# A change to a kernel

A Trainium2 kernel in Tile for eight cores. Each change is traced through the code before it is run; then its result is given, and at the end why.

## The inputs

From the reference program:

~~~python
D_MODEL = 1024
BATCH = 1
SEQ = 256
DEPTH = 2
HEAD_DIM = 64
HEADS_A = 8
HEADS_B = 8
HEADS_C = 8
WIDTH = HEADS_A * HEAD_DIM
N_BRANCH = 3
ROPE_DIM = HEAD_DIM // 4
ROPE_THETA = 500000.0
MOBA_BLOCK = 256
MOBA_TOPK = 3
MOBA_Q_CHUNK = 32
IDX_HEADS = 8
IDX_DIM = 64
DSA_TOPK_MAX = 256
Q_BLOCK = 128
RMS_EPS = 1e-6
SECTION_SIZES = (
    WIDTH, WIDTH, WIDTH, WIDTH,
    WIDTH, WIDTH, WIDTH, WIDTH,
    WIDTH, WIDTH, WIDTH, WIDTH,
    IDX_HEADS * IDX_DIM, IDX_DIM, IDX_HEADS,
    HEADS_C,
    N_BRANCH * D_MODEL,
)
D_IN = sum(SECTION_SIZES)
SPLIT_POINTS = tuple(int(v) for v in np.cumsum(SECTION_SIZES)[:-1])
kernel_name = "hybrid_moba_dsa_fox_gated_trunk"
_drawn_inputs = setup_float32
def setup_float32(seed: int = 0) -> dict:
    key = jax.random.key(0)
    ks = jax.random.split(key, 8)
    x = jax.random.normal(ks[0], (BATCH, SEQ, D_MODEL), jnp.float32)
    norm_gain = 1.0 + 0.05 * jax.random.normal(ks[1], (DEPTH, D_MODEL), jnp.float32)
    w_in = jax.random.normal(ks[2], (DEPTH, D_MODEL, D_IN), jnp.float32) * D_MODEL ** -0.5
    forget_bias = 3.0 + 0.5 * jax.random.normal(ks[3], (DEPTH, HEADS_C), jnp.float32)
    w_branch = jax.random.normal(ks[4], (DEPTH, N_BRANCH, WIDTH, D_MODEL), jnp.float32) * WIDTH ** -0.5
    w_out = jax.random.normal(ks[5], (DEPTH, D_MODEL, D_MODEL), jnp.float32) * (0.5 * D_MODEL ** -0.5)
    final_gain = 1.0 + 0.05 * jax.random.normal(ks[6], (D_MODEL,), jnp.float32)
    return {"x": x, "norm_gain": norm_gain, "w_in": w_in, "forget_bias": forget_bias,
            "w_branch": w_branch, "w_out": w_out, "final_gain": final_gain}
def setup_float32(seed=0):
    import zlib
    import numpy as np
    out = dict(_drawn_inputs(seed))
    spreads = {}
    factors = {'norm_gain': 4.025}
    for name, (base, spread) in spreads.items():
        noise = np.random.default_rng([zlib.crc32(name.encode()), seed]).standard_normal(out[name].shape)
        drawn = base * np.exp(spread * noise) if base else spread * noise
        out[name] = __import__('jax').numpy.asarray(drawn.astype(out[name].dtype))
    for name, factor in factors.items():
        out[name] = (out[name] * factor).astype(out[name].dtype)
    return out
def setup_inputs():
    return {k: jnp.asarray(v).astype(jnp.bfloat16) for k, v in setup_float32(0).items()}
~~~

## The kernel

This version passes the check below. Parts that the changes do not touch are left out, as marked.

~~~python
import math
import numpy as np
import ml_dtypes
import concourse.bass as bass
import concourse.tile as tile
from concourse import mybir
from concourse.masks import make_identity
F32 = mybir.dt.float32
BF = mybir.dt.bfloat16
F16 = mybir.dt.float16
ALU = mybir.AluOpType
ACT = mybir.ActivationFunctionType
AX = mybir.AxisListType
NEG = -1.0e30
MARK = -3.0e38
EPS = 1e-6
def input_shard_spec():
    c8 = ("core_a", "core_b", "hbm")
    return {
        "w_branch": (None, None, None, c8),
        "w_out": (None, None, c8),
        "forget_bias": (None, c8),
        "final_gain": (c8,),
    }
def _tables():
# ... lines 26 to 29 left out
    C = np.ones((64, 256), np.float32)
    S = np.zeros((64, 256), np.float32)
# ... lines 32 to 44 left out
    Z = np.zeros((128, 144), np.float32)
# ... lines 46 to 56 left out
def kernel(tc, ins, outs):
    with tc.manual_schedule():
        _kernel(tc, ins, outs)
def _kernel(tc, ins, outs):
    nc = tc.nc
    out = outs[0]
    V, A, PE, G = nc.vector, nc.scalar, nc.tensor, nc.gpsimd
# ... lines 64 to 72 left out
    RS = 0.125 ** 0.5
    from contextlib import ExitStack
    from itertools import chain
    with ExitStack() as es:
# ... lines 77 to 79 left out
        tmp = es.enter_context(tc.sbuf_pool(name="tmp", bufs=3))
        pj = es.enter_context(tc.psum_pool(name="ps", bufs=2))
        pa = es.enter_context(tc.psum_pool(name="pa", bufs=4))
        pn = es.enter_context(tc.psum_pool(name="ps2", bufs=2))
        g16 = cst.tile([8, 128], BF, name="g16")
        nc.scalar.dma_start(out=g16[:], in_=ins["norm_gain"][0].rearrange("(k p) -> k p", p=128))
        eye = cst.tile([128, 128], BF, name="eye")
        make_identity(nc, eye[:])
        xn = sb.tile([128, 2, 1024], BF, name="xn")
        for j in range(2):
            nc.sync.dma_start(out=xn[:, j, :], in_=x_in[128 * j:128 * j + 128, :])
        fc = cst.tile([128, 273], F32, name="fc")
        bfc = cst.tile([128, 8, 128], BF, name="bfc")
        I1, I2 = bfc[:, 0, :], bfc[:, 0:2, :].rearrange("p a b -> p (a b)")
        BQ, BT = bfc[:, 2, :], bfc[:, 3, :]
        TRI = bfc[:, 4, :]
        TRIF = bfc[:, 4:6, :].rearrange("p a b -> p (a b)")
        FUL = bfc[:, 5, :]
        NEGI = bfc[:, 6, :]
        PERM = bfc[:, 7, :]
        I32, ONE1 = fc[:, 0:128], fc[:, 272:273]
        rope = cst.tile([128, 512], F32, name="rope")
# ... lines 102 to 105 left out
        KI, WI, FI, MG = 6656, 6720, 6728, 6736
        WT, WN, WM, WB, WO = [], [], [], [], []
        own = {}
        def weights(l):
            WT.append(wp.tile([128, 8, 4, 128], BF, name=f"wt{l}"))
            WN.append(wp.tile([128, 8, 386], BF, name=f"wn{l}"))
            WM.append(wp.tile([128, 8, 3, 128], BF, name=f"wm{l}"))
            WB.append(wp.tile([128, 3, 4, 128], BF, name=f"wb{l}"))
            WO.append(wp.tile([128, 8, 128], BF, name=f"wo{l}"))
# ... lines 115 to 118 left out
        def load(dst, src, gate=False):
            if gate:
                G.memset(dst if len(dst.shape) == 2 else dst[:, 0], 0.0)
            nc.sync.dma_start(out=dst, in_=src)
        def sect(l, off, n, dyn=True):
            W = w_in[l].rearrange("(k p) c -> p k c", p=128)
            return W[:, :, bass.ds(pid * n + off, n)] if dyn else W[:, :, off:off + n]
        def load_a(l, gate=False):
            load(WT[l][:, :, 0, 0:64], sect(l, offs["qi"], 64), gate)
            if l:
                load(WT[l][:, :, 0, 64:128], sect(l, KI, 64, False))
        def load_c(l, gate=False):
            load(WT[l][:, :, 1, 0:64], sect(l, offs["qC"], 64), gate)
            load(WT[l][:, :, 1, 64:128], sect(l, offs["kC"], 64))
        def load_wf(l):
            with nc.allow_non_contiguous_dma("two columns"):
                load(WN[l][:, :, 192:193], sect(l, WI, 1))
                load(WN[l][:, :, 193:194], sect(l, FI, 1))
        def load_qk(l, t, gate=False):
            for h, c in enumerate("AB"):
                load(WT[l][:, :, 2 + t, 64 * h:64 * h + 64], sect(l, offs["qk"[t] + c], 64), gate and h == 0)
        def load_vg(l, lo, hi, gate=False):
            for n in range(lo, hi):
                c = 64 * n + 2 * (n // 3)
                load(WN[l][:, :, c:c + 64], sect(l, offs["vg"[n // 3] + "ABC"[n % 3]], 64), gate and n == lo)
        def load_m(l, n, gate=False):
            load(WM[l][:, :, n, :], sect(l, MG + 1024 * n, 128), gate)
        def load_b(l, gate=False):
            load(WB[l][:], w_br[l].rearrange("n (p a) c -> p n a c", a=4), gate)
        def load_o(l, gate=False):
            load(WO[l][:], w_o[l].rearrange("(k p) c -> p k c", p=128), gate)
# ... lines 150 to 158 left out
        own["fb"] = cst.tile([128, 2], BF, name="fb")
        with nc.allow_non_contiguous_dma("tiny"):
            load(own["fb"][:], ins["forget_bias"].rearrange("l o -> o l").to_broadcast([128, 2]))
        own["cz"] = cst.tile([80, 256], F32, name="cz")
# ... lines 163 to 166 left out
        def load_small():
            own["xo"] = sb.tile([128, 2, 128], BF, name="xo")
            load(own["xo"][:], x_in[:, bass.ds(pid * 128, 128)].rearrange("(j p) d -> p j d", p=128))
            with nc.allow_non_contiguous_dma("tiny"):
                own["g1"] = cst.tile([128, 1], BF, name="g1")
                load(own["g1"][:], ins["norm_gain"][1:2, bass.ds(pid * 128, 128)].rearrange("o p -> p o"))
                own["fg"] = cst.tile([128, 128], BF, name="fg")
                load(own["fg"][:], ins["final_gain"].rearrange("(o p) -> o p", o=1).to_broadcast([128, 128]))
        D = {}
        shared = []
        def dst(name, shape, dt):
            D[name] = sb.tile(shape, dt, name="d_" + name)
            shared.append(D[name][:])
        for l in range(2):
            dst(f"qi{l}", [128, 2, 2, 8, 16], F16)
            dst(f"w{l}", [128, 2], F32)
            dst(f"mk{l}", [128, 3, 128], BF)
            for n in "ACB":
                dst(f"o{n}{l}", [128, 8 if l == 0 else 4, 256], F16)
        for j in range(2):
            for n in ("mg0", "ml0", "mg1", "fx"):
                dst(f"{n}{j}", [128, 8, 128], F16)
            D[f"fs{j}"] = sb.tile([128, 9], F32, name=f"d_fs{j}")
            shared.append(D[f"fs{j}"][:, 0:8])
        dst("xh", [128, 8, 256], F16)
        dst("xl", [128, 8, 256], F16)
        dst("ss", [8, 256], F32)
        nsem = len(shared) + 2
        with tc.collective(replica_groups=groups, shared_outs=shared, sems=nsem) as cc:
            sems = dict(zip([*D.keys(), "xh1", "xl1"], cc.sems))
            def send(name, src, half=None, **kw):
                d = D[name][:, 0:8] if name[:2] == "fs" else D[name][:] if half is None else D[name][:, :, 128 * half:128 * half + 128]
                sem = sems[name + "1" if half else name]
                inc = cc.remote_dma_broadcast_einops(d, src, remote_sem=sem, **kw)
                cc.wait_inc(sem, inc, acquire=[d])
            mhalf = cst.tile([128, 2], F32, name="mhalf")
            G.memset(mhalf[:], -0.5)
            thr = cst.tile([80, 1], F32, name="thr")
# ... lines 205 to 207 left out
            hb = cst.tile([48, 64], F32, name="hb")
            G.memset(hb[:], 0.0)
            VHs = []
            for l in range(2):
                VH = sb.tile([128, 2, 3, 65], F16, name=f"VH{l}")
                G.memset(VH[:, :, :, 64:65], 1.0)
                VHs.append(VH)
            I16 = cst.tile([128, 128], F16, name="I16")
            G.tensor_copy(I16[:], eye[:])
            wz = cst.tile([128, 256], BF, name="wz")
            V.memset(wz[:], 0.0)
            wa = cst.tile([1, 8], F32, name="wa")
            V.memset(wa[:], 0.0)
            A.activation(wa[:], wa[:], ACT.Exp)
            def warm(p, n):
                for _ in range(n):
                    PE.matmul(p[:], wz[:, 128:256], wz[:, 0:p.shape[1]], start=True, stop=True, skip_group_check=True)
            XH = sb.tile([128, 8, 256], BF, name="XH0")
            XL = sb.tile([128, 8, 256], BF, name="XL0")
            ss = sb.tile([128, 2], F32, name="ss0")
            p_a0 = pj.tile([128, 256], F32, name="pj", tag="pj")
            warm(p_a0, 11)
            mm = lambda o, lt, rr, st=False, sp=False: PE.matmul(o, lt, rr, start=st, stop=sp, skip_group_check=True)
            H = [slice(128 * j, 128 * j + 128) for j in range(2)]
            gp = pn.tile([128, 8], BF, name="pn", tag="pn")
            PE.transpose(gp[:], g16[:], eye[0:8, 0:8])
            gTf = cst.tile([128, 8], F32, name="gTf")
            A.activation(gTf[:], gp[:], ACT.Copy)
            junk = tmp.tile([128, 1024], BF, name="junk", bufs=2)
            V.scalar_tensor_tensor(junk[:], xn[:, 0, :], 1.0, xn[:, 0, :], ALU.mult, ALU.mult, accum_out=ss[:, 0:1])
            p_b0 = pj.tile([128, 256], F32, name="pj", tag="pj")
            for k in range(8 + 3):
                if k < 8:
                    pt = pa.tile([128, 256], BF, name="at", tag="at")
                    for j in range(2):
                        PE.transpose(pt[:, H[j]], xn[:, j, 128 * k:128 * k + 128], eye[:])
                    A.activation(XH[:, k, :], pt[:], ACT.Copy, scale=gTf[:, k:k + 1])
                    V.scalar_tensor_tensor(XL[:, k, :], pt[:], gTf[:, k:k + 1], XH[:, k, :], ALU.mult, ALU.subtract)
                if k == 3:
                    warm(p_a0, 7)
# ... lines 248 to 252 left out
            junk = tmp.tile([128, 1024], BF, name="junk", bufs=2)
            A.activation(junk[:], xn[:, 1, :], ACT.Square, accum_out=ss[:, 1:2])
            def norm_r(l, ss_ap):
                ms = sb.tile([128, 2], F32, name=f"ms{l}")
                if l == 1:
                    A.activation(ms[:], ss_ap, ACT.Copy, scale=1.0 / 1024, bias=EPS)
                else:
                    G.tensor_scalar(ms[:], ss_ap, 1.0 / 1024, EPS, ALU.mult, ALU.add)
                r = sb.tile([128, 2], F32, name=f"r{l}")
                G.tensor_tensor(r[:], ms[:], mhalf[:], ALU.pow)
                return r
            fbf = cst.tile([128, 2], F32, name="fbf")
            for l in range(2):
                hp = l == 0
                wt, wn, wm, wb, wo = WT[l], WN[l], WM[l], WB[l], WO[l]
                if l == 1:
                    XH, XL = D["xh"], D["xl"]
                VH = VHs[l]
                def proj_t(t, two, mid=None, p=None, half=8):
                    p = p or pj.tile([128, 256], F32, name="pj", tag="pj")
                    X = (XH, XL) if two else (XH,)
                    w = wt[:, :, t, :] if t < 4 else wm[:, :, t - 4, :]
                    n = 8 * len(X)
                    for i in range(n):
                        if i == half and mid:
                            mid()
                        mm(p[:], w[:, i % 8, :], X[i // 8][:, i % 8, :], i == 0, i == n - 1)
                    return p
                st = {}
                def sums():
                    sp = pn.tile([128, 2], F32, name="pn", tag="pn")
                    for j in range(2):
                        PE.matmul(sp[:, j:j + 1], D["ss"][:, 128 * j:128 * j + 128], ONE1[0:8], start=True, stop=True)
                    st["r"] = norm_r(1, sp[:])
                r = None
                sh = tmp.tile([128, 256], F32, name="sh", tag="sh")
                u = tmp.tile([128, 256], F32, name="u", tag="u")
                rb = sb.tile([128, 256], F32, name=f"rb{l}")
                rh = sb.tile([128, 2], F32, name=f"rh{l}")
                rk = sb.tile([80, 128], F32, name=f"rk{l}")
                Cr = sb.tile([128, 256], F32, name=f"Cr{l}")
                Sr = sb.tile([128, 256], F32, name=f"Sr{l}")
                TA = sb.tile([128, 2, 256], F16, name=f"TA{l}")
                TC = sb.tile([64, 2, 2, 256], F16, name=f"TC{l}")
                TQ = sb.tile([128, 2, 256], F16, name=f"TQ{l}")
                TK = sb.tile([128, 2, 256], F16, name=f"TK{l}")
                uc = tmp.tile([64, 2, 256], F32, name="uc", tag="uc", bufs=1)
                wf = sb.tile([128, 2], F32, name=f"wf{l}")
                z = sb.tile([128, 2], F32, name=f"z{l}")
                az = sb.tile([128, 2], F32, name=f"az{l}")
                lf = sb.tile([128, 2], F32, name=f"lf{l}")
                lh = sb.tile([128, 2, 2], F16, name=f"lh{l}")
                rw = sb.tile([128, 2, 256], F32, name=f"rw{l}")
                wk = [sb.tile([80, 128], F32, name=f"wk{l}{i}") for i in range(3)]
                VL = sb.tile([128, 2, 3, 64], F16, name=f"VL{l}") if hp else None
                sg = sb.tile([128, 2, 3, 64], F32, name=f"sg{l}")
                qd, wd = D[f"qi{l}"], D[f"w{l}"]
                cz1 = own["cz"][:, 128:256]
                def spread_r():
                    rbp = pn.tile([128, 256], F32, name="pn", tag="pn")
                    for j in range(2):
                        PE.matmul(rbp[:, 128 * j:128 * j + 128], r[:, j:j + 1].to_broadcast([128, 128]), I32, start=True, stop=True)
                    return rbp
                def rope_a(p, lo=0):
# ... lines 317 to 321 left out
                    E = G if c.stop < 256 else V
# ... lines 323 to 329 left out
                def tables(rbp):
                    A.activation(rb[:], rbp[:], ACT.Copy, scale=RS)
                    if not hp:
                        G.tensor_copy(rk[:], rb[0:80, 0:128])
# ... lines 334 to 344 left out
                def qk_c(p):
                    for h in range(2):
                        V.tensor_tensor(uc[:, h, :] if hp else TC[:, 0, h], p[64 * h:64 * h + 64], rb[64 * h:64 * h + 64], ALU.mult)
                    if hp:
                        A.activation(TC[:, 0], uc[:], ACT.Copy)
                def send_w(cols):
                    for j in range(2):
                        if not (hp and j == 0):
                            V.tensor_copy(wf[:, j:j + 1], cols[j][:, 0:1])
                    send(f"w{l}", wf[:], rearrange="R (S p) j -> S (R p) j")
                def forget(cols):
                    if l == 0:
                        V.tensor_copy(fbf[:], own["fb"][:])
                    for j in range(2 if l == 0 else 0):
                        V.tensor_scalar(z[:, j:j + 1], cols[j][:, 1:2], r[:, j:j + 1], fbf[:, l:l + 1], ALU.mult, ALU.add)
                    A.activation(az[:], z[:], ACT.Abs)
                    A.activation(az[:], az[:], ACT.Exp, scale=-1.0)
                    A.activation(az[:], az[:], ACT.Ln, bias=1.0)
                def forget_end():
                    V.scalar_tensor_tensor(lf[:], z[:], 0.0, az[:], ALU.min, ALU.subtract)
                    yield
                    V.tensor_copy(lh[:, 0], lf[:])
                    yield
                    V.tensor_tensor(lh[:, 1], lf[:], lh[:, 0], ALU.subtract)
                    yield
                def roped(p, th):
                    sh = tmp.tile([128, 256], F32, name="shp", tag="shp", bufs=2)
                    pc = tmp.tile([128, 256], F32, name="pc", tag="pc", bufs=2)
                    V.stream_shuffle(sh[:], p[:], swap)
                    A.activation(pc[:], p[:], ACT.Copy)
                    G.tensor_tensor(pc[:], pc[:], Cr[:], ALU.mult)
                    yield
                    V.tensor_tensor(sh[:], sh[:], Sr[:], ALU.mult)
                    G.tensor_tensor(pc[:], pc[:], sh[:], ALU.add)
                    A.activation(th[:, 0, :], pc[:], ACT.Copy)
                    if hp:
                        G.tensor_tensor(th[:, 1, :], pc[:], th[:, 0, :], ALU.subtract)
                    yield
                def roped_pe(p, th):
                    pc = tmp.tile([128, 256], F16, name="pch", tag="pch", bufs=2)
                    A.activation(pc[:], p[:], ACT.Copy)
                    yield
                    rot = pa.tile([128, 256], F32, name="at", tag="at")
                    mm(rot[:], PERM, pc[:], True, True)
                    sh = tmp.tile([128, 256], F32, name="shp", tag="shp", bufs=2)
                    A.activation(sh[:], rot[:], ACT.Copy)
                    G.tensor_tensor(th[:, 1, :], pc[:], Cr[:], ALU.mult)
                    G.tensor_tensor(sh[:], sh[:], Sr[:], ALU.mult)
                    G.tensor_tensor(th[:, 0, :], th[:, 1, :], sh[:], ALU.add)
                    yield
                def idx():
                    for j in (1, 0):
                        n = 128 * (j + 1)
                        p = pa.tile([128, 256], F32, name="at", tag="at")
                        for i, (a, b) in enumerate([(0, 0), (0, 1), (1, 0)]):
                            PE.matmul(p[:, 0:n], qd[64:128, a, j, :, :].rearrange("q r p -> q (r p)"), TA[64:128, b, 0:n], start=i == 0, stop=i == 2)
                        V.tensor_scalar(rw[:, j, 0:n], p[:, 0:n], 0.0, wd[:, j:j + 1], ALU.max, ALU.mult)
                def sel():
                    isc = pa.tile([80, 128], F32, name="at", tag="at")
                    mm(isc[:], I1[0:80, 0:80], own["czb"][:], True)
                    for b, (j, ko) in enumerate([(1, 0), (1, 128), (0, 0)]):
                        mm(isc[:], fc[:, 128 + 64 - 32 * b:128 + 144 - 32 * b], rw[:, j, ko:ko + 128], False, b == 2)
                    V.tensor_tensor(wk[0][:], isc[:], rk[:], ALU.mult)
                def natural(p, j, lo, hi, mid=None, at=4):
                    X = (XH, XL) if hp else (XH,)
                    n = 8 * len(X)
                    for i in range(n):
                        if i == at and mid:
                            mid()
                        mm(p[:, 0:hi - lo], X[i // 8][:, i % 8, 128 * j:128 * j + 128], wn[:, i % 8, lo:hi], i == 0, i == n - 1)
                def values(p, j, hi=True, lo=True):
                    pv = p[:, 0:192].rearrange("t (n d) -> t n d", n=3)
                    if hi:
                        A.activation(VH[:, j, :, 0:64], pv, ACT.Copy, scale=r[:, j:j + 1])
                    if hp and lo:
                        V.scalar_tensor_tensor(VL[:, j], pv, r[:, j:j + 1], VH[:, j, :, 0:64], ALU.mult, ALU.subtract)
                def silu(g, j):
                    th = tmp.tile([128, 192], F32, name="thg", tag="thg")
                    gr = tmp.tile([128, 192], F32, name="gr", tag="gr")
                    A.activation(th[:], g, ACT.Tanh, scale=rh[:, j:j + 1])
                    A.activation(gr[:], g, ACT.Copy, scale=rh[:, j:j + 1])
                    if hp:
                        G.tensor_scalar(th[:], th[:], 1.0, None, ALU.add)
                    elif j == 0:
                        A.activation(th[:], th[:], ACT.Copy, bias=1.0)
                    else:
                        return lambda: V.scalar_tensor_tensor(sg[:, j].rearrange("t n d -> t (n d)"), th[:], 1.0, gr[:], ALU.add, ALU.mult)
                    mul = lambda: G.tensor_tensor(sg[:, j].rearrange("t n d -> t (n d)"), th[:], gr[:], ALU.mult)
                    if hp or j == 0:
                        mul()
                    return mul
                m64 = sb.tile([80, 64], F32, name=f"m64{l}")
                plan = {}
                def topk():
                    cur = 0
                    for step in range(15):
                        m8 = m64[:, 8 * (step // 2):8 * (step // 2) + 8]
                        if step % 2 == 0:
                            V.max(out=m8, in_=wk[cur][:])
                        else:
                            nx = 1 if cur != 1 else 2
                            V.match_replace(out=wk[nx][:], in_to_replace=m8, in_values=wk[cur][:], imm_value=MARK)
                            cur = nx
                        next(plan.get(step, iter(())), None)
                        yield
                tk = topk()
                MK = D[f"mk{l}"]
                class Head:
                    def __init__(s, n, Q, K, b):
                        s.n, s.Q, s.K, s.b, s.e, s.h = n, Q, K, b, b + 64, "ABC".index(n)
                    def scores(s):
                        Q, K, b, e, n = s.Q, s.K, s.b, s.e, s.n
                        pool = (pn, "pn") if hp else (pj, "pj")
                        new = lambda: pool[0].tile([128, 384], F32, name=pool[1], tag=pool[1]) if n == "B" else pa.tile([128, 384], F32, name="at", tag="at")
                        S = s.S = new()
                        parts = [(0, 0), (0, 1), (1, 0)] if hp else [(0, 0)]
                        if n != "B":
                            mm(S[:, 0:128], I1, BQ, True)
                            mm(S[:, 256:384], I1, BQ)
                        if n == "C":
                            for h in range(2):
                                l0 = lh[:, h, 0:1].to_broadcast([128, 128])
                                l1 = lh[:, h, 1:2].to_broadcast([128, 128])
                                mm(S[:, 0:128], l0, TRI)
                                mm(S[:, 128:384], l0, TRIF)
                                mm(S[:, 256:384], l1, TRI)
                        for a, c in parts if n != "B" else parts[:1]:
                            mm(S[:, 0:128], Q[b:e, c, 0:128], K[b:e, a, 0:128], n == "B" and (a, c) == (0, 0))
                            yield
                            mm(S[:, 128:384], Q[b:e, c, 128:256], K[b:e, a, 0:256])
                            yield
                        if n != "B":
                            return
                        T = s.T = new()
                        st = True
                        for a, c in parts:
                            mm(T[:, 0:256], K[b:e, a, 0:128], Q[b:e, c, 0:256], st)
                            yield
                            mm(T[:, 256:384], K[b:e, a, 128:256], Q[b:e, c, 128:256])
                            yield
                            st = False
                    def mask(s):
                        S, T = s.S, s.T
                        mm(S[:, 0:128], NEGI, MK[:, 2, :])
                        mm(S[:, 128:384], NEGI, MK[:, 0:2, :].rearrange("q b k -> q (b k)"), False, True)
                        mm(T[:, 0:128], MK[:, 2, :], NEGI)
                        mm(T[:, 128:256], MK[:, 0, :], NEGI)
                        mm(T[:, 256:384], MK[:, 1, :], NEGI)
                    def rowmax(s):
                        S = s.S
                        nm = tmp.tile([128, 2], BF, name="nm", tag="nm") if s.n == "B" else tmp.tile([128, 2], F32, name="nmf", tag="nmf")
                        s.nm = nm
                        with nc.allow_low_precision("row max in bf16"):
                            V.tensor_reduce(nm[:, 0:1], S[:, 0:128], AX.X, ALU.max, negate=True)
                            yield
                            V.tensor_reduce(nm[:, 1:2], S[:, 128:384], AX.X, ALU.max, negate=True)
                            yield
                    def rowmax_pieces(s):
                        s.nm = tmp.tile([128, 2], F32, name="nmf", tag="nmf")
                        pm = tmp.tile([128, 6], F32, name="pm", tag="pm", bufs=1)
                        for i in range(6):
                            V.tensor_reduce(pm[:, i:i + 1], s.S[:, 64 * i:64 * i + 64], AX.X, ALU.max)
                            yield
                        V.tensor_reduce(s.nm[:, 0:1], pm[:, 0:2], AX.X, ALU.max, negate=True)
                        V.tensor_reduce(s.nm[:, 1:2], pm[:, 2:6], AX.X, ALU.max, negate=True)
                        yield
                    def expo(s):
                        nm = s.nm
                        s.P = tmp.tile([128, 384], F16, name="P", tag="P")
                        if s.n != "B":
                            s.N = tmp.tile([128, 384], F16, name="N", tag="N")
                            A.activation(s.N[:, 0:128], s.S[:, 0:128], ACT.Exp, bias=nm[:, 0:1])
                            A.activation(s.N[:, 128:384], s.S[:, 128:384], ACT.Exp, bias=nm[:, 1:2])
                            return
                        T = s.T
                        mm(T[:, 0:128], nm[:, 0:1].to_broadcast([128, 128]), I1)
                        mm(T[:, 128:384], nm[:, 1:2].to_broadcast([128, 128]), I2, False, True)
                        A.activation(s.P[:], T[:], ACT.Exp)
                    def turn(s):
                        pt = pa.tile([128, 384], F16, name="at", tag="at")
                        for i in range(3):
                            PE.transpose(pt[:, 128 * i:128 * i + 128], s.N[:, 128 * i:128 * i + 128], I16[:])
                        A.activation(s.P[:], pt[:], ACT.Copy)
                    def pv(s, norm=True):
                        O = s.O = pa.tile([128, 2, 65], F32, name="at", tag="at")
                        P, head = s.P, s.h
                        prs = [(0, 0, 0), (1, 1, 0), (1, 2, 1)]
                        for i, (j, blk, ch) in enumerate(prs):
                            mm(O[:, j, :], P[:, 128 * blk:128 * blk + 128], VH[:, ch, head, :], i == 0, not hp and i == 2)
                        if hp:
                            for i, (j, blk, ch) in enumerate(prs):
                                mm(O[:, j, 0:64], P[:, 128 * blk:128 * blk + 128], VL[:, ch, head, :], False, i == 2)
                        if norm:
                            s.norm()
                    def norm(s):
                        O, head = s.O, s.h
                        rc = tmp.tile([128, 2], F32, name="rc", tag="rc")
                        V.reciprocal(rc[:], O[:, :, 64])
                        w = 128 if hp else 64
                        t16 = s.t16 = tmp.tile([128, 2, w], F16, name="t16", tag="t16")
                        tgt = tmp.tile([128, 2, 64], F32, name="t32", tag="t32") if hp else t16
                        for j in range(2):
                            V.scalar_tensor_tensor(tgt[:, j, 0:64].rearrange("t (a p) -> t p a", a=4), O[:, j, 0:64].rearrange("t (p a) -> t p a", a=4), rc[:, j:j + 1],
                                                   sg[:, j, head, :].rearrange("t (p a) -> t p a", a=4), ALU.mult, ALU.mult)
                        if hp:
                            if s.n == "B":
                                V.tensor_copy(t16[:, :, 0:64], tgt[:])
                                V.tensor_tensor(t16[:, :, 64:128], tgt[:], t16[:, :, 0:64], ALU.subtract)
                            else:
                                A.activation(t16[:, :, 0:64], tgt[:], ACT.Copy)
                                G.tensor_tensor(t16[:, :, 64:128], tgt[:], t16[:, :, 0:64], ALU.subtract)
                    def out(s):
                        w = 128 if hp else 64
                        pt = pa.tile([w, 256], F16, name="at", tag="at")
                        for j in range(2):
                            PE.transpose(pt[:, 128 * j:128 * j + 128], s.t16[:, j, :], I16[:])
                        ot = tmp.tile([w, 256], F16, name="ot", tag="ot")
                        A.activation(ot[:], pt[:], ACT.Copy)
                        send(f"o{s.n}{l}", ot[:], repeat="R (j p) f -> S (R p) j f", sizes=dict(j=w // 16))
                HA, HB, HC = Head("A", TQ, TK, 0), Head("B", TQ, TK, 64), Head("C", TC[:, :, 0, :], TC[:, :, 1, :], 0)
                def now(g):
                    for _ in g:
                        pass
                def run(*heads):
                    heads = list(heads)
                    while heads:
                        for h in list(heads):
                            if next(h, True):
                                heads.remove(h)
                gated = {}
                def branch(n, merge=True):
                    d = D[f"o{n}{l}"]
                    y = pn.tile([128, 256], F32, name="pn", tag="pn") if hp else pj.tile([128, 256], F32, name="pj", tag="pj")
                    nk = 8 if hp else 4
                    for k in range(nk):
                        mm(y[:], wb[:, "ABC".index(n), k % 4, :], d[:, k, :], k == 0, k == nk - 1)
                    if not merge:
                        return y
                    g = tmp.tile([128, 256], F32, name="gy", tag="gy")
                    V.scalar_tensor_tensor(g[:], gated[n][:], 1.0, y[:], ALU.add, ALU.mult)
                    return g
                def gate(n, mid=None, raw=True):
                    p = proj_t(4 + "ABC".index(n), hp, mid)
                    if raw:
                        gate_raw(n, p)
                    return p
                def gate_raw(n, p):
                    raw = tmp.tile([128, 256], F32, name="raw", tag="raw")
                    if n == "B":
                        V.tensor_tensor(raw[:], p[:], rb[:], ALU.mult)
                    else:
                        A.activation(raw[:], p[:], ACT.Copy)
                        G.tensor_tensor(raw[:], raw[:], rb[:], ALU.mult)
                    gated[n] = raw
                def gtanh(n):
                    A.activation(gated[n][:], gated[n][:], ACT.Tanh, scale=0.5 / RS)
                left = [(n, i) for n in "ACB" for i in range(16 if hp else 8)]
                gp = {}
                def pump(m):
                    for _ in range(m):
                        n, i = left.pop(0)
                        if i == 0:
                            gp[n] = pj.tile([128, 256], F32, name="pj", tag="pj") if hp else pn.tile([128, 256], F32, name="pn", tag="pn")
                        mm(gp[n][:], wm[:, i % 8, "ABC".index(n), :], (XH, XL)[i // 8][:, i % 8, :], i == 0, i == (15 if hp else 7))
                if hp:
                    r = norm_r(0, ss[:])
# ... lines 611 to 613 left out
                    qk_c(p_b0)
                    p_1 = proj_t(2, True)
                    gT1 = roped(p_1, TQ)
                    next(gT1)
                    p_2 = proj_t(3, True)
                    gT2 = roped(p_2, TK)
                    next(gT2)
                    V.tensor_tensor(TC[:, 1], uc[:], TC[:, 0], ALU.subtract)
                    pnat = [pn.tile([128, 194], F32, name="pn", tag="pn") for _ in range(2)]
                    cols = [p[:, 192:194] for p in pnat]
                    natural(pnat[0], 0, 0, 194)
                    values(pnat[0], 0, lo=False)
                    next(gT1)
                    natural(pnat[1], 1, 0, 194)
                    V.tensor_copy(wf[:, 0:1], cols[0][:, 0:1])
                    values(pnat[0], 0, hi=False)
                    send_w(cols)
                    load_m(0, 1, True)
                    load_b(0)
                    own["czb"] = cst.tile([80, 128], BF, name="czb")
# ... lines 634 to 639 left out
                    load_vg(1, 0, 1)
                    values(pnat[1], 1, lo=False)
                    forget(cols)
                    idx()
                    values(pnat[1], 1, hi=False)
                    next(gT2)
                    pg = [pj.tile([128, 192], F32, name="pj", tag="pj") for _ in range(2)]
                    natural(pg[0], 0, 194, 386)
                    sel()
                    natural(pg[1], 1, 194, 386)
                    silu(pg[0][:], 0)
                    silu(pg[1][:], 1)
                    fe = forget_end()
                    plan.update({0: fe, 1: fe, 2: fe})
                    for _ in range(3):
                        next(tk)
                    run(chain(HC.scores(), HA.scores()), HB.scores())
                    mc, ma = HC.rowmax(), HA.rowmax()
                    plan.update({7: mc, 8: mc, 10: ma, 11: ma})
                    for _ in range(6):
                        next(tk)
                    HC.expo()
                    pump(9)
                    HC.turn()
                    for _ in range(3):
                        next(tk)
                    HA.expo()
                    pump(5)
                    HC.pv(False)
                    pump(4)
                    HA.turn()
                    pump(4)
                    HA.pv(False)
                else:
                    pw = pn.tile([128, 2, 2], F32, name="pn", tag="pn")
                    cols = [pw[:, j, :] for j in range(2)]
                    p_a = [pj.tile([128, 128], F32, name="pj", tag="pj") for _ in range(2)]
                    warm(p_a[0], 4)
                    def narrow(j):
                        for i in range(16):
                            mm(pw[:, j, :], (XH, XL)[i // 8][:, i % 8, H[j]], wn[:, i % 8, 192:194], i == 0 and j == 0, i == 15)
# ... lines 681 to 688 left out
                    sp = pn.tile([128, 2], F32, name="pn", tag="pn")
                    for j in range(2):
                        PE.matmul(sp[:, j:j + 1], D["ss"][:, 128 * j:128 * j + 128], ONE1[0:8], start=True, stop=True)
                    r = norm_r(1, sp[:])
                    narrow(0)
                    narrow(1)
                    pt = pa.tile([128, 256], F32, name="at", tag="at")
                    for j in range(2):
                        PE.transpose(pt[:, H[j]], xo[:, H[j]], I32)
                    xt = sb.tile([128, 256], F32, name="xt")
                    A.activation(xt[:], pt[:], ACT.Copy)
                    xo = xt
                    rope_a(p_a[1], 128)
                    rbp = spread_r()
                    send_w(cols)
                    load_vg(1, 4, 6, True)
                    for n in (0, 2, 1):
                        load_m(1, n)
# ... lines 707 to 709 left out
                    for j in range(2):
                        A.activation(z[:, j:j + 1], cols[j][:, 1:2], ACT.Identity, scale=r[:, j:j + 1], bias=fbf[:, 1:2])
                    p_b = proj_t(1, False, mid=idx, half=4)
                    qk_c(p_b)
                    forget(cols)
                    p_1 = proj_t(2, False, mid=sel, half=1)
                    gT1 = roped_pe(p_1, TQ)
                    next(gT1)
                    p_2 = proj_t(3, False, mid=lambda: next(gT1), half=4)
                    fe = forget_end()
                    plan.update({0: fe, 1: fe, 2: fe})
                    for _ in range(5):
                        next(tk)
                    gT2 = roped_pe(p_2, TK)
                    next(gT2)
                    pnat = [pn.tile([128, 386], F32, name="pn", tag="pn") for _ in range(2)]
                    run(HC.scores())
                    now(gT2)
                    A.activation(wa[:], wa[:], ACT.Tanh)
                    natural(pnat[0], 0, 0, 386)
                    values(pnat[0], 0)
                    silu(pnat[0][:, 194:386], 0)
                    mx = HC.rowmax_pieces()
                    plan.update({i: mx for i in range(7, 14)})
                    for _ in range(9):
                        next(tk)
                    HC.expo()
                    natural(pnat[1], 1, 0, 386, lambda: run(HB.scores(), HA.scores()), 5)
                    values(pnat[1], 1)
                    silu_mul = silu(pnat[1][:, 194:386], 1)
                    HC.turn()
                    pump(4)
                for _ in tk:
                    pass
                V.tensor_copy(hb[0:16], m64[32:48, ::-1])
                V.tensor_copy(hb[32:48], m64[0:16, ::-1])
                V.tensor_copy(thr[64:80], m64[64:80, 63:64])
                V.tensor_tensor(hb[:], hb[:], m64[0:48], ALU.max)
                V.tensor_reduce(thr[0:48], hb[:], AX.X, ALU.min)
                mk = sb.tile([80, 128], BF, name=f"mk{l}")
                V.scalar_tensor_tensor(mk[:], wk[0][:], thr[:], cz1, ALU.is_lt, ALU.max)
                for b in range(3):
                    inc = cc.remote_dma_broadcast_einops(MK[:, b, :], mk[32 * b:32 * b + 16, :], remote_sem=sems[f"mk{l}"], repeat="R p f -> S (R p) f")
                cc.wait_inc(sems[f"mk{l}"], 3 * inc, acquire=[MK[:]])
                if l == 0:
                    load_qk(1, 0, True)
                def gates_seen():
                    seen = tmp.tile([128, 2], F32, name="seen", tag="seen")
                    V.tensor_copy(seen[:], sg[:, :, 0, 0])
                if hp:
                    gates_seen()
                    HC.norm()
                    HA.norm()
                    gate_raw("A", gp["A"])
                    pump(4)
                    HB.mask()
                    now(HB.rowmax())
                    pump(2)
                    HC.out()
                    pump(3)
                    HB.expo()
                    HA.out()
                    pump(3)
                    gate_raw("C", gp["C"])
                    HB.pv()
                    pump(11)
                    HB.out()
                    load_qk(1, 1, True)
                    pump(3)
                    gate_raw("B", gp["B"])
                    gtanh("C")
                    gtanh("A")
                    gtanh("B")
                    gc = branch("C")
                else:
                    now(HA.rowmax())
                    HA.expo()
                    silu_mul()
                    HB.mask()
                    now(HB.rowmax())
                    gates_seen()
                    pump(1)
                    HC.pv()
                    pump(3)
                    HB.expo()
                    gate_raw("A", gp["A"])
                    HA.turn()
                    pump(2)
                    HB.pv()
                    HC.out()
                    HA.pv()
                    pump(3)
                    HB.out()
                    gtanh("A")
                    pump(3)
                    gate_raw("C", gp["C"])
                    HA.out()
                    gtanh("C")
                    pump(5)
                    gc = branch("C")
                    pump(3)
                    gate_raw("B", gp["B"])
                    gtanh("B")
                nk = 8 if hp else 4
                def half(n, j):
                    y = pa.tile([128, 128], F32, name="at", tag="at")
                    for k in range(nk):
                        mm(y[:], wb[:, "ABC".index(n), k % 4, :], D[f"o{n}{l}"][:, k, H[j]], k == 0, k == nk - 1)
                    return y
                def add_a(j):
                    ga = tmp.tile([128, 128], F32, name="gya", tag="gya")
                    V.scalar_tensor_tensor(ga[:], gated["A"][:, H[j]], 1.0, ya[j][:], ALU.add, ALU.mult)
                    V.tensor_tensor(gc[:, H[j]], gc[:, H[j]], ga[:], ALU.add)
# ... lines 823 to 827 left out
                for j in range(2):
                    g = tmp.tile([128, 128], F32, name="gyb", tag="gyb")
                    m16 = sb.tile([128, 2 if hp else 1, 128], F16, name=f"m16{l}{j}")
                    V.scalar_tensor_tensor(g[:], gated["B"][:, H[j]], 1.0, yb[j][:], ALU.add, ALU.mult)
# ... lines 832 to 837 left out
                if hp:
                    xo = sb.tile([128, 256], F32, name="xo0")
                    pt = pa.tile([128, 256], BF, name="at", tag="at")
                    for j in range(2):
                        PE.transpose(pt[:, 128 * j:128 * j + 128], own["xo"][:, j, :], I1)
                    A.activation(xo[:], pt[:], ACT.Copy)
                    g1f = cst.tile([128, 1], F32, name="g1f")
                    V.tensor_copy(g1f[:], own["g1"][:])
                    s1 = sb.tile([1, 256], F32, name="s1")
                nh = 2 if hp else 1
                y = [pa.tile([128, 128], F32, name="at", tag="at") for _ in range(2)]
                warm(y[0], 22)
                xn1 = sb.tile([128, 256], F32, name=f"xo{l + 1}")
# ... lines 851 to 854 left out
                sq = [sb.tile([128, 128], F32, name=f"sq{l}{j}") for j in range(2)]
                xs = [sb.tile([128, 3 - nh, 128] if l else [128, 2, 128], F16, name=f"xs{l}{j}") for j in range(2)]
                for j in range(2):
# ... lines 858 to 864 left out
                    else:
                        V.tensor_tensor(xs[j][:, 0, :], xn1[:, H[j]], own["fg"][:], ALU.mult)
                        s2 = sb.tile([128, 1], F32, name=f"s2{j}")
# ... lines 868 to 871 left out
                def tail_sum(j, sq=sq):
                    sp = pn.tile([1, 128], F32, name="pn", tag="pn")
                    PE.matmul(sp[:], ONE1, sq[j][:], start=True, stop=True)
                    A.activation(s1[:, H[j]], sp[:], ACT.Copy)
                    if j == 1:
                        send("ss", s1[:], repeat="R p f -> S (R p) f")
                        load_vg(1, 1, 4, True)
        res = sb.tile([128, 2, 1024], BF, name="res")
        rv = res[:].rearrange("p j (r e) -> p j r e", r=8)
        ov = out[0].rearrange("(j p) d -> p j d", p=128)
        rf = [sb.tile([128, 1], F32, name=f"rf{j}") for j in range(2)]
# ... lines 883 to 885 left out
        for j in range(2):
            fx = D[f"fx{j}"]
            V.tensor_scalar_mul(rv[:, j, 0:6], fx[:, 0:6], rf[j][:])
            A.activation(rv[:, j, 6:8], fx[:, 6:8], ACT.Copy, scale=rf[j][:])
            if j == 0:
                nc.sync.dma_start(out=ov[:, 0, :], in_=res[:, 0, :])
# ... lines 892 to 895 left out
~~~

## The check

Each version is built for the chip and then run in the instruction-level simulator with its race detector on. The run must end, and the outputs must be finite and agree with the reference within bounds. A version can fail by a data race, a semaphore race, a deadlock, NaN or inf, wrong values, a read of memory that it has not written, or a refusal by the build. The simulator fills memory that was never written with NaN and refuses most reads of bytes that still belong to an earlier tile. Tile gives a tile its slot at its first write; tiles of one tag take their slots in the order in which the code first writes them, while other ready work may be reordered; a deadlock over slots is found when the kernel is built. The race detector takes semaphore waits and drains, with what follows from them, as order. Queue order serves between TensorE's matmuls and transposes, except in the row-tile case below; on another engine it does not order a compute instruction's write after an earlier compute instruction's read, whatever the distance. It also counts as data races, when nothing orders them, two engines on one PSUM bank and 32-partition quadrant, reads included; two matmuls from different row tiles of one tiling mode into one bank and quadrant; and two Pool instructions in which different Q7 cores both read or both write the same 16 partitions, the cores being counted from each operand's start partition. A wait on an engine's compute instruction covers its earlier compute instructions. Most reads of SBUF or PSUM bytes last written under another tensor's name are refused, padding included.

## Change 1, to the kernel above

~~~diff
--- before.py
+++ after.py
@@ -452,22 +452,23 @@
                 class Head:
                     def __init__(s, n, Q, K, b):
                         s.n, s.Q, s.K, s.b, s.e, s.h = n, Q, K, b, b + 64, "ABC".index(n)
-                    def scores(s):
-                        Q, K, b, e, n = s.Q, s.K, s.b, s.e, s.n
-                        pool = (pn, "pn") if hp else (pj, "pj")
-                        new = lambda: pool[0].tile([128, 384], F32, name=pool[1], tag=pool[1]) if n == "B" else pa.tile([128, 384], F32, name="at", tag="at")
-                        S = s.S = new()
-                        parts = [(0, 0), (0, 1), (1, 0)] if hp else [(0, 0)]
-                        if n != "B":
-                            mm(S[:, 0:128], I1, BQ, True)
-                            mm(S[:, 256:384], I1, BQ)
-                        if n == "C":
+                    def bias(s):
+                        S = s.S = pa.tile([128, 384], F32, name="at", tag="at")
+                        mm(S[:, 0:128], I1, BQ, True)
+                        mm(S[:, 256:384], I1, BQ)
+                        if s.n == "C":
                             for h in range(2):
                                 l0 = lh[:, h, 0:1].to_broadcast([128, 128])
                                 l1 = lh[:, h, 1:2].to_broadcast([128, 128])
                                 mm(S[:, 0:128], l0, TRI)
                                 mm(S[:, 128:384], l0, TRIF)
                                 mm(S[:, 256:384], l1, TRI)
+                    def scores(s):
+                        Q, K, b, e, n = s.Q, s.K, s.b, s.e, s.n
+                        pool = (pn, "pn") if hp else (pj, "pj")
+                        new = lambda: pool[0].tile([128, 384], F32, name=pool[1], tag=pool[1])
+                        S = s.S = new() if n == "B" else s.S
+                        parts = [(0, 0), (0, 1), (1, 0)] if hp else [(0, 0)]
                         for a, c in parts if n != "B" else parts[:1]:
                             mm(S[:, 0:128], Q[b:e, c, 0:128], K[b:e, a, 0:128], n == "B" and (a, c) == (0, 0))
                             yield
@@ -520,11 +521,15 @@
                         mm(T[:, 0:128], nm[:, 0:1].to_broadcast([128, 128]), I1)
                         mm(T[:, 128:384], nm[:, 1:2].to_broadcast([128, 128]), I2, False, True)
                         A.activation(s.P[:], T[:], ACT.Exp)
+                    def turn_pe(s):
+                        s.pt = pa.tile([128, 384], F16, name="at", tag="at")
+                        for i in range(3):
+                            PE.transpose(s.pt[:, 128 * i:128 * i + 128], s.N[:, 128 * i:128 * i + 128], I16[:])
+                    def turn_act(s):
+                        A.activation(s.P[:], s.pt[:], ACT.Copy)
                     def turn(s):
-                        pt = pa.tile([128, 384], F16, name="at", tag="at")
-                        for i in range(3):
-                            PE.transpose(pt[:, 128 * i:128 * i + 128], s.N[:, 128 * i:128 * i + 128], I16[:])
-                        A.activation(s.P[:], pt[:], ACT.Copy)
+                        s.turn_pe()
+                        s.turn_act()
                     def pv(s, norm=True):
                         O = s.O = pa.tile([128, 2, 65], F32, name="at", tag="at")
                         P, head = s.P, s.h
@@ -653,6 +658,8 @@
                     plan.update({0: fe, 1: fe, 2: fe})
                     for _ in range(3):
                         next(tk)
+                    HA.bias()
+                    HC.bias()
                     run(chain(HC.scores(), HA.scores()), HB.scores())
                     mc, ma = HC.rowmax(), HA.rowmax()
                     plan.update({7: mc, 8: mc, 10: ma, 11: ma})
@@ -723,6 +730,8 @@
                     gT2 = roped_pe(p_2, TK)
                     next(gT2)
                     pnat = [pn.tile([128, 386], F32, name="pn", tag="pn") for _ in range(2)]
+                    HA.bias()
+                    HC.bias()
                     run(HC.scores())
                     now(gT2)
                     A.activation(wa[:], wa[:], ACT.Tanh)
@@ -736,7 +745,6 @@
                     HC.expo()
                     natural(pnat[1], 1, 0, 386, lambda: run(HB.scores(), HA.scores()), 5)
                     values(pnat[1], 1)
-                    silu_mul = silu(pnat[1][:, 194:386], 1)
                     HC.turn()
                     pump(4)
                 for _ in tk:
@@ -784,24 +792,25 @@
                 else:
                     now(HA.rowmax())
                     HA.expo()
-                    silu_mul()
+                    silu_mul = silu(pnat[1][:, 194:386], 1)
                     HB.mask()
                     now(HB.rowmax())
                     gates_seen()
-                    pump(1)
+                    silu_mul()
                     HC.pv()
+                    HA.turn_pe()
+                    pump(2)
+                    HB.expo()
+                    HA.turn_act()
+                    gate_raw("A", gp["A"])
                     pump(3)
-                    HB.expo()
-                    gate_raw("A", gp["A"])
-                    HA.turn()
-                    pump(2)
                     HB.pv()
                     HC.out()
                     HA.pv()
                     pump(3)
                     HB.out()
                     gtanh("A")
-                    pump(3)
+                    pump(4)
                     gate_raw("C", gp["C"])
                     HA.out()
                     gtanh("C")
~~~

### Trace

1. The diff, hunk by hunk.
 - `scores` loses its bias matmuls to a new `bias(s)`. That method takes an `at` tile `[128, 384]` F32 (1536 bytes, one bank) for heads A and C.
 - `turn` is split into `turn_pe` (an `at` tile in F16, three PE transposes) and `turn_act` (ScalarE copy into `s.P`).
 - Layer 0: `HA.bias()` and `HC.bias()` precede the scores.
 - Layer 1: the same pair precedes `run(HC.scores())`.
 - Layer 1: `silu(pnat[1]...)` leaves its place before `HC.turn()`.
 - Layer 1 tail: `silu` comes after `HA.expo()`, `silu_mul()` comes after `gates_seen()`, `turn_pe`/`turn_act` surround `HB.expo()`, and the `pump` counts change.

2. Does `bias` read `lh` before it is written? `HC.bias` uses `lh[:, h, ...]`. In layer 0 the plan puts `fe` at steps 0, 1 and 2, and three `next(tk)` calls run before the bias. They write `lf`, `lh[:, 0]` and `lh[:, 1]` in turn. In layer 1 five `next(tk)` calls run first. The three writes precede the bias in both layers.

3. Does the split break accumulation in the bank? `mm(S[:, 0:128], I1, BQ, True)` clears the bank's bits. `mm(S[:, 256:384], I1, BQ)` then finds clear bits and overwrites. For head A, columns 128:256 are first written by `mm(S[:, 128:384], Q..., K...)`, which overwrites there and adds in 256:384. For head C, `TRIF` does so earlier. The Trainium skill states that rule for a matmul without `first_mm`. A and C have separate tiles and two live tiles do not share a bank, so neither start clears the other. The row tiles also stay apart: A and C use rows 0:64, B uses rows 64:128 in its own banks, and each bias is a full 128-row matmul on the same queue.

4. Is there a slot cycle on `at` (4 slots)? Layer 0, in write order:
 - idx p(j=1), p(j=0), isc, HA.S, HC.S, C's pt, C's O, A's pt, A's O.
 - HC.S takes the slot of p(j=1), read by the rectifying `tensor_scalar`. C's pt takes that of p(j=0). C's O takes that of isc, read by `wk[0]`.
 - By A's pt and A's O, HC.S and HA.S are released, since `HC.expo()` and `HA.expo()` come before both. All the readers come earlier.

 Layer 1, in write order: HA.S, HC.S, rot2, C's pt, C's O, A's pt, B's O, C's out, A's O.
 - By C's O, rot2, HC.S and C's pt have been read, and `HA.expo()` precedes `HC.pv()`.
 - By A's pt, HC.S is released, and `HC.expo()` is much earlier.
 - By B's O, rot2 has been read too, which `now(gT2)` did.
 - C's O is read by `s.norm()`, emitted within `HC.pv()`, ahead of A's O.

 No cycle is visible.

5. The `P` tag has 3 buffers. In layer 1 the first writes now come as C, B, A, since `turn_act` follows `HB.expo()`. Three tiles in three slots, so the changed order blocks nothing. `HA.turn_pe` reads `s.N`, written by `HA.expo()`.

6. Slots of `pn` (2) in layer 1: pnat[0], pnat[1], then gp["A"], gp["C"], gp["B"]. gp["A"] takes pnat[0]'s slot, whose last reads are `silu(pnat[0]...)`. gp["C"] needs pnat[1] released. The later `silu(pnat[1][:, 194:386], 1)` reads it on ScalarE. gp["C"] begins at the ninth pumped matmul: `pump(4)`, then `pump(2)` makes 6, and the following `pump(3)` reaches index 8. The silu is emitted before that, so there is no cycle here.

7. What does `silu` return and who writes `sg[:, 1]`? For layer 1, `hp` is False and j is 1. Neither `if hp` nor `elif j == 0` is taken, and the `else` returns a lambda holding the only write of `sg[:, 1]`: `V.scalar_tensor_tensor(sg[:, j]..., th[:], 1.0, gr[:], ALU.add, ALU.mult)`. Calling `silu` alone writes only `th` and `gr`. `sg[:, 0]` is written by `mul()` on GpSimd for j=0.

8. Who reads `sg` first? The new tail is `now(HA.rowmax())`, `HA.expo()`, `silu_mul = silu(...)`, `HB.mask()`, `now(HB.rowmax())`, `gates_seen()`, `silu_mul()`. `gates_seen` issues `V.tensor_copy(seen[:], sg[:, :, 0, 0])`. That slice is `[128, 2]`: j=0 and j=1, branch 0, element 0. The j=1 element belongs to `sg[:, 1]`, whose sole writer is the lambda called on the next line. Formerly `silu_mul()` stood before `HB.mask()`, ahead of this read.

9. Might an older write cover those bytes? `sg = sb.tile([128, 2, 3, 64], F32, name=f"sg{l}")` gives layer 1 its own tile, `sg1`, distinct from layer 0's `sg0`. No printed line clears it. Tile orders an access after earlier writes of the tile; the write of `sg[:, 1]` is later in the code and on the same engine, so it can only be ordered after the read. Either the bytes are unwritten and hold NaN, or they were last written under another name. Both are a read of memory that this tile has not written, whatever the schedule. `seen` is used nowhere else, so the NaN would stay local. The fault is the read itself.

10. Pump counts in layer 1: 4 before the tail, then 2+3+3+4+5+3 = 20, total 24 = 3 × 8, so the list is emptied exactly. But where does `gate_raw("A", gp["A"])` now stand? Before the change `pump(1)` and `pump(3)` raised 4 to 8 ahead of it. Now only `pump(2)` precedes it, which makes 6. Matmuls i=6 and i=7 for A come in the next `pump(3)`. `raw` therefore copies a sum over 6 of the 8 contraction chunks, and `gtanh("A")` turns it into a wrong gate for branch A. For C, 4+2+3+3+4 = 16, complete at `gate_raw("C", ...)`. For B, 24. The A gate alone is a second, certain fault: finite and wrong in value.

11. Remaining orders. `HC.pv()` now follows `silu_mul()`, so its `norm` reads a written `sg[:, j, head]`. `HB.pv` and `HA.pv` come later still. `values(pnat[1], 1)` precedes the PVs, so `VH` is ready.

12. Weighing. The scores and turn splits look sound in bits and slots. Two faults are certain: the read of `sg[:, 1, 0, 0]` by `gates_seen()` before its only write, and the gate of branch A taken after 6 of 8 matmuls. On the Vector queue the first comes earlier, and it stops a simulator that refuses unwritten reads. The partial gate would show only in the final comparison. The expected first failure is the unwritten read.

Verdict before the run: it reads memory that it has not written, or goes out of bounds (chance of passing: 2 in 100).

### Result

The version read memory that it had not written, or went out of bounds.

~~~text
concourse.bass_interp.WorkerFailure: Worker process crashed during simulation: 1 (exit code 1), 2 (exit code 1), 5 (exit code 1), 6 (exit code 1), 7 (exit code 1), 8 (exit code 1)
Worker 1 raised RuntimeError: Attempt to read data for sbuf tensor sg1_962 (id: 162) accessed memory that's partially uninitialized
(The other workers' errors are in this exception's `raised`, and on stderr.)
~~~

## Trying a fix

Steps 7 to 9 found it: sg1_962 (id 162) is layer 1's `sg`, partially uninitialized because `gates_seen()` reads `sg[:, 1, 0, 0]` before `silu_mul()`. That line must come first. Step 10's gate A has 4+2=6 matmuls; reading it after `pump(3)` supplies all eight.

~~~diff
--- before.py
+++ after.py
@@ -796,6 +796,6 @@
                     HB.mask()
                     now(HB.rowmax())
+                    silu_mul()
                     gates_seen()
-                    silu_mul()
                     HC.pv()
                     HA.turn_pe()
@@ -803,6 +803,6 @@
                     HB.expo()
                     HA.turn_act()
+                    pump(3)
                     gate_raw("A", gp["A"])
-                    pump(3)
                     HB.pv()
                     HC.out()
~~~

Both halves of `sg1` are written before `gates_seen()`. Gate A is read after nine pumped matmuls: its eight and the first of C, which takes the slot of `pnat[1]` after the silu reads it. B starts only at index 16, after gate A is read. The total stays 24. The remaining risk is an ordering or slot fault in the split scores and turn that the early stop hid; the recount shows none. Chance of passing: 88 in 100.

The patched version passed the check.

The run confirms that the two swaps together pass; the gate swap was not run alone, and the patched version was not run on a chip. The patch cures the read of `sg[:, 1]` by putting its write first. It keeps the split scores and turn and leaves `silu_mul()` below `now(HB.rowmax())`. It gives up only the new places of `gates_seen()` ahead of it and `gate_raw("A", ...)` ahead of `pump(3)`.

## Why change 1 failed

The check's rule decides: a Vector copy's read of never-written bytes is refused, whether or not its result is used. In the passing kernel `silu_mul()` before `HB.mask()` protected the copy.

For this read only the checker objects: `seen` is used nowhere else, so on a chip an arbitrary value would be discarded (not run).

The early gate is a separate fault: a copy is ordered only after matmuls earlier in the code.

The trace in hindsight. Step 8 decided it, with step 7's finding that the lambda alone writes `sg[:, 1]`.

Step 5 gives the order C, B, A rightly, but "now" and "the changed order" are false: before the change `HC.turn()`, `HB.expo()`, `HA.turn()` already gave C, B, A, so nothing changed.

Step 10's counts hold, and the patched version, with `pump(3)` before `gate_raw("A", gp["A"])`, has 9 matmuls there. The effect of the early gate on the output was not run alone.

Step 12 is wrong to compare the two faults "On the Vector queue": `gate_raw("A", ...)` runs on ScalarE and GpSimd, and only the copy in `gates_seen()` is a Vector instruction. The conclusion does not need the comparison, since this partial sum, of matmuls with `skip_group_check=True`, is a read of written bytes and does not stop the simulator.

To carry over. When a deferred write, such as a returned lambda, is moved down a schedule, check every reader of its tile between the old and new places, including a copy whose result nothing uses. When `pump` counts are shifted, recount the matmuls issued before each `gate_raw`.
